# A change to a kernel

A Trainium2 kernel in Tile. Each change is traced through the code before it is run; then its result is given, and at the end why.

## The inputs

From the reference program:

~~~python
D_MODEL = 1024
BATCH = 1
SEQ = 512
DEPTH = 2
N_HEADS_ATTN = 8
HEAD_DIM = 64
ATTN_WIDTH = N_HEADS_ATTN * HEAD_DIM
ROPE_DIM = HEAD_DIM // 4
ROPE_THETA = 500000.0
IDX_HEADS = 8
IDX_DIM = 64
IDX_ROPE_DIM = IDX_DIM // 4
INDEX_TOPK = 256
Q_BLOCK = 64
LRU_WIDTH = 512
LRU_BLOCKS = 8
LRU_BLOCK_DIM = LRU_WIDTH // LRU_BLOCKS
CONV_WIDTH = 4
LRU_C = 8.0
GMLP_WIDTH = 512
GMLP_GROUPS = 8
GMLP_GROUP_DIM = GMLP_WIDTH // GMLP_GROUPS
CHUNK = 128
N_BRANCH = 3
BRANCH_WIDTH = 512
FFN_DIM = 4 * D_MODEL
PLE_DIM = 256
EPS = 1e-6
IN_SPLITS = (ATTN_WIDTH, ATTN_WIDTH, ATTN_WIDTH, IDX_HEADS * IDX_DIM, IDX_DIM, IDX_HEADS,
             LRU_WIDTH, LRU_WIDTH, GMLP_WIDTH, GMLP_WIDTH, N_BRANCH * D_MODEL)
IN_WIDTH = sum(IN_SPLITS)
kernel_name = 'hybrid_dsa_rglru_gmlp_block'
_drawn_inputs = setup_inputs
def setup_inputs(seed: int = 0) -> dict:
    key = jax.random.key(seed)
    ks = jax.random.split(key, 32)
    f32 = jnp.float32
    def nrm(k, shape, fan_in):
        return jax.random.normal(k, shape, f32) * (fan_in ** -0.5)
    def gain(k, n):
        return 1.0 + 0.05 * jax.random.normal(k, (DEPTH, n), f32)
    u = jax.random.uniform(ks[10], (DEPTH, LRU_WIDTH), f32, 0.9, 0.999)
    base = u ** (1.0 / LRU_C)
    lru_lambda = jnp.log(base) - jnp.log1p(-base)
    return {
        'x': jax.random.normal(ks[0], (BATCH, SEQ, D_MODEL), f32),
        'p': jax.random.normal(ks[1], (DEPTH, BATCH, SEQ, PLE_DIM), f32),
        'positions': jnp.broadcast_to(jnp.arange(SEQ, dtype=jnp.int32), (BATCH, SEQ)),
        'g_pre_mix': gain(ks[2], D_MODEL),
        'w_in': nrm(ks[3], (DEPTH, D_MODEL, IN_WIDTH), D_MODEL),
        'conv_w': nrm(ks[4], (DEPTH, CONV_WIDTH, LRU_WIDTH), CONV_WIDTH),
        'conv_b': 0.01 * jax.random.normal(ks[5], (DEPTH, LRU_WIDTH), f32),
        'w_rg_a': nrm(ks[6], (DEPTH, LRU_BLOCKS, LRU_BLOCK_DIM, LRU_BLOCK_DIM), LRU_BLOCK_DIM),
        'b_rg_a': 0.01 * jax.random.normal(ks[7], (DEPTH, LRU_WIDTH), f32),
        'w_rg_x': nrm(ks[8], (DEPTH, LRU_BLOCKS, LRU_BLOCK_DIM, LRU_BLOCK_DIM), LRU_BLOCK_DIM),
        'b_rg_x': 0.01 * jax.random.normal(ks[9], (DEPTH, LRU_WIDTH), f32),
        'lru_lambda': lru_lambda,
        'g_gmlp_v': gain(ks[11], GMLP_WIDTH),
        'w_spatial': nrm(ks[12], (DEPTH, GMLP_GROUPS, CHUNK, CHUNK), CHUNK),
        'b_spatial': 1.0 + 0.1 * jax.random.normal(ks[13], (DEPTH, GMLP_GROUPS, CHUNK), f32),
        'w_branch': nrm(ks[14], (DEPTH, N_BRANCH, BRANCH_WIDTH, D_MODEL), BRANCH_WIDTH),
        'w_out': nrm(ks[15], (DEPTH, D_MODEL, D_MODEL), D_MODEL),
        'g_post_mix': gain(ks[16], D_MODEL),
        'g_pre_ffn': gain(ks[17], D_MODEL),
        'w_ffn_up': nrm(ks[18], (DEPTH, D_MODEL, FFN_DIM), D_MODEL),
        'w_ffn_down': nrm(ks[19], (DEPTH, FFN_DIM, D_MODEL), FFN_DIM),
        'g_post_ffn': gain(ks[20], D_MODEL),
        'w_ple': nrm(ks[21], (DEPTH, PLE_DIM, D_MODEL), PLE_DIM),
        'w_ple_gate': nrm(ks[22], (DEPTH, D_MODEL, D_MODEL), D_MODEL),
        'g_post_ple': gain(ks[23], D_MODEL),
    }
def setup_inputs(seed=0):
    import zlib
    import numpy as np
    out = dict(_drawn_inputs(seed))
    spreads = {}
    factors = {'b_rg_a': 64.0, 'b_rg_x': 47.956, 'g_gmlp_v': 2.892, 'conv_b': 2.887}
    for name, (base, spread) in spreads.items():
        noise = np.random.default_rng([zlib.crc32(name.encode()), seed]).standard_normal(out[name].shape)
        drawn = base * np.exp(spread * noise) if base else spread * noise
        out[name] = __import__('jax').numpy.asarray(drawn.astype(out[name].dtype))
    for name, factor in factors.items():
        out[name] = (out[name] * factor).astype(out[name].dtype)
    return out
~~~

## The kernel

This version passes the check below. Parts that the changes do not touch are left out, as marked.

~~~python
from contextlib import contextmanager
import concourse.bass as bass
import concourse.tile as tile
from concourse import mybir
from concourse._compat import with_exitstack
from concourse.masks import make_identity
F32 = mybir.dt.float32
F32R = mybir.dt.float32r
BF16 = mybir.dt.bfloat16
I32 = mybir.dt.int32
AF = mybir.ActivationFunctionType
ALU = mybir.AluOpType
PSUM = bass.MemoryType.PSUM
DEPTH = 2
S = 512
D = 1024
KT = 8
TOPK = 128
EPS = 1e-6
NEG = -1.0e30
IDX_SCALE = (64 ** -0.5) * (8 ** -0.5)
ATT_SCALE = 64 ** -0.5
TILES = (
    ["ki"]
    + [f"qi{j}" for j in range(4)]
    + [f"q{j}" for j in range(4)]
    + [f"k{j}" for j in range(4)]
    + [f"xr{j}" for j in range(4)]
    + [f"gr{j}" for j in range(4)]
    + [f"zu{j}" for j in range(4)]
    + [f"g{n}_{d}" for n in range(3) for d in range(8)]
)
TILE_AT = {n: i for i, n in enumerate(TILES)}
V_PRE, V_POST, V_FFN, V_PFFN, V_PPLE = 0, 8, 16, 24, 32
V_CW, V_CB, V_BA, V_BX, V_LAM, V_GV = 40, 56, 60, 64, 68, 72
NVEC = 76
def f32v(ap):
    return ap.bitcast(F32)
@with_exitstack
def hybrid_block_kernel(ctx, tc, xT, pT, pos, vec, bsp, freq, w_in, w_tok, w_lru, w_sp, w_br, w_out, w_up, w_dn, w_ple, w_gate, out, depth=DEPTH, dbg=None):
    nc = tc.nc
    V, A, G, PE = nc.vector, nc.scalar, nc.gpsimd, nc.tensor
    cp = ctx.enter_context(tc.tile_pool(name="cp", bufs=1))
    wp = ctx.enter_context(tc.tile_pool(name="wp", bufs=1))
    tp = ctx.enter_context(tc.tile_pool(name="tp", bufs=1))
    ep = ctx.enter_context(tc.tile_pool(name="ep", bufs=1))
    pp = ctx.enter_context(tc.tile_pool(name="pp", bufs=1, space=PSUM))
    uid = [0]
    def nm(p):
        uid[0] += 1
        return f"{p}_{uid[0]}"
    def tmp(dt=F32):
        return tp.tile([128, S], dt, tag="tmp", name=nm("tmp"), bufs=NTMP)
    def small(n, tag="sm", bufs=8):
        return cp.tile([128, n], F32, tag=tag, name=nm(tag), bufs=bufs)
    def bank():
        return pp.tile([128, 512], F32, tag="ps", name=nm("ps"), bufs=8)
    def slot(tag, dt=F32, big=False):
        return cp.tile([128, 4, S] if big else [128, S], dt, tag=tag, name=nm(tag))
    NTMP = 11
    FULL = slice(0, S)
    HALVES = (slice(0, S // 2), slice(S // 2, S))
    def width(r):
        return r.stop - r.start
    NWB = 4
    LAG = 1
    TAIL = 3
    LEAD = 256
    ATT = 13
    WARM = 120
    FIRST = [0, 1, 4]
    for n, tag, bufs in ((4, "sm", 8), (4, "rt", 4), (32, "wi", 2), (8, "m8", 4), (1, "cnt", 4), (4, "sp8", 2), (4, "nsp8", 2), (2, "mx", 8), (8, "gp", 2)):
        small(n, tag, bufs)
    vecs = [(ep if l else cp).tile([128, NVEC], F32, tag=f"vec{l}", name=f"vec{l}") for l in range(depth)]
    ident = ep.tile([128, 128], F32, tag="ident", name="ident")
# ... lines 76 to 79 left out
    ones2 = ep.tile([128, 2], F32, tag="ones2", name="ones2")
    V.memset(ones2, 1.0)
    mhalf = ep.tile([128, 4], F32, tag="mhalf", name="mhalf")
    V.memset(mhalf, -0.5)
    BIAS = [ep.tile([128, 128 * (t + 1)], BF16, tag=f"bias{t}", name=f"bias{t}") for t in range(4)]
    V.memset(BIAS[3], 1.0)
    wps = bank()
    for _ in range(WARM):
        PE.matmul(wps[:, 0:64], BIAS[3][:, 0:128], BIAS[3][:, 0:64], start=True, stop=True)
    tri = BIAS[0]
    G.memset(tri, 0.0)
    G.affine_select(out=tri, in_=tri, compare_op=ALU.is_ge, fill=NEG, base=0, pattern=[[-1, 128]], channel_multiplier=1)
    fq = ep.tile([128, 8], F32, tag="fq", name="fq")
    posi = ep.tile([128, 4], I32, tag="posi", name="posi")
    cp.tile([128, LEAD // 4], F32, tag="lead", name="lead")
    X = [cp.tile([128, S], F32, tag=f"X{k}", name=f"X{k}") for k in range(KT)]
    ropeC = cp.tile([128, S], F32, tag="ropeC", name="ropeC")
    ropeS = cp.tile([128, S], F32, tag="ropeS", name="ropeS")
    def rope_tables():
# ... lines 99 to 101 left out
        angs = [buf[:, 32 * i:32 * i + 32] for i in range(5)]
        ang = angs.pop()
        a3 = ang.rearrange("p (t f) -> p t f", t=4)
        V.tensor_tensor(a3, pf[:, :, None].to_broadcast([128, 4, 8]), fq[:, None, :].to_broadcast([128, 4, 8]), op=ALU.mult)
# ... lines 106 to 110 left out
        for dst, quarter in ((ropeC, 0.25), (ropeS, 0.0)):
            n = angs.pop()
            V.tensor_scalar(n, ang, 1.0 / two_pi, quarter, op0=ALU.mult, op1=ALU.add)
            V.tensor_scalar(n, n, magic, magic, op0=ALU.add, op1=ALU.subtract)
            r = angs.pop()
            V.scalar_tensor_tensor(r, n, -c1, ang, op0=ALU.mult, op1=ALU.add)
            V.scalar_tensor_tensor(r, n, -c2, r, op0=ALU.mult, op1=ALU.add)
# ... lines 118 to 121 left out
            r3 = r.rearrange("p (t f) -> p t f", t=4)
            tok = tmp()
            t4 = tok.rearrange("p (t h c) -> p t h c", t=4, h=2)
            V.memset(tok, 1.0 if quarter else 0.0)
            for h in range(2):
                V.tensor_scalar(t4[:, :, h, 0:8], r3, 1.0 if quarter else -1.0, None, op0=ALU.mult)
                V.tensor_copy(t4[:, :, h, 8:16], r3)
            ps = bank()
            for t in range(4):
                PE.transpose(ps[:, t * 128:(t + 1) * 128], tok[:, t * 128:(t + 1) * 128], ident)
            A.copy(dst, ps)
    order = []
    for l in range(depth):
        def t_in(n, l=l):
            order.append((("in", l, n), w_in[l, TILE_AT[n]]))
        def t_tok(n, l=l):
            for c in range(4):
                order.append((("tok", l, n, c), w_tok[l, n, c]))
        for j in range(4):
            t_in(f"xr{j}")
        t_in("ki")
        for j in range(4):
            t_in(f"qi{j}")
        t_tok(1)
        for j in range(4):
            t_in(f"zu{j}")
        order.append((("sp", l), w_sp[l]))
        for j in range(4):
            t_in(f"gr{j}")
        order.append((("lru", l), w_lru[l]))
        for d in range(8):
            t_in(f"g2_{d}")
# ... lines 154 to 166 left out
        for d in range(8):
            order.append((("out", l, d), w_out[l, d]))
        def up(hq):
            for i in range(8):
                order.append((("up", l, hq, i), w_up[l, hq * 8 + i]))
        def down(hq):
            for d in range(8):
                order.append((("dn", l, hq, d), w_dn[l, hq, d]))
        up(0)
        up(1)
        down(0)
        up(2)
        down(1)
        up(3)
        down(2)
        down(3)
        for c in range(2):
            order.append((("ple", l, c), w_ple[l, c]))
        for d in range(8):
            order.append((("gate", l, d), w_gate[l, d]))
    prepared = {}
    LA = NWB - 1
    nprep = [0]
    nget = [0]
    def prep():
        i = nprep[0]
        nprep[0] += 1
        key, src = order[i]
        raw = wp.tile([128, 1024], F32, tag="wr", name=nm("wr"), bufs=3)
        nc.sync.dma_start(raw, src)
        if key[0] == "sp":
            r3 = raw.rearrange("p (g t) -> p g t", g=8)
            G.affine_select(out=r3, in_=r3, compare_op=ALU.is_ge, fill=0.0, base=0, pattern=[[0, 8], [1, 128]], channel_multiplier=-1)
        hi = wp.tile([128, 1024], F32R, tag="wh", name=nm("wh"), bufs=NWB)
        lo = wp.tile([128, 1024], F32R, tag="wl", name=nm("wl"), bufs=NWB)
        A.copy(hi, raw)
        V.tensor_sub(lo, raw, f32v(hi))
        prepared[key] = (hi, lo)
    def getw(key, ahead=LA):
        assert order[nget[0]][0] == key, (order[nget[0]][0], key)
        nget[0] += 1
        while nprep[0] < min(nget[0] + ahead, len(order)):
            prep()
        return prepared.pop(key)
    clk = [0.0]
    later = []
    queues = []
    def defer(us, fn):
        later.append((clk[0] + us, uid[0], fn))
        uid[0] += 1
    def run_later(force=False):
        while later:
            later.sort(key=lambda e: e[:2])
            if not force and later[0][0] > clk[0]:
                return
            later.pop(0)[2]()
    def add_task(q, gen):
        q["wait"].append(gen)
    def run_tasks():
        for q in queues:
            while len(q["act"]) < q["max"] and q["wait"]:
                q["act"].append([clk[0], q["wait"].pop(0)])
            for a in list(q["act"]):
                if a[0] <= clk[0]:
                    try:
                        a[0] = clk[0] + next(a[1])
                    except StopIteration:
                        q["act"].remove(a)
    def tick(us):
        clk[0] += us
        run_later()
        run_tasks()
    def finish(q):
        run_later(force=True)
        while q["act"] or q["wait"]:
            tick(0.3)
    def mm3(ps, wh, wl, xh, xl, start, stop):
        PE.matmul(ps, wh, xh, start=start, stop=False)
        PE.matmul(ps, wl, xh, start=False, stop=False)
        PE.matmul(ps, wh, xl, start=False, stop=stop)
    def gemm(ps, w, xs, kk, c0=0, st=None, r=FULL):
        h3, l3 = [v.rearrange("p (k c) -> p k c", k=kk) for v in w]
        for k in range(kk):
            if st is not None and k == kk - 2:
                st.partial()
            mm3(ps, h3[:, k, c0:c0 + 128], l3[:, k, c0:c0 + 128], xs[k][0][:, r], xs[k][1][:, r], k == 0, k == kk - 1)
            tick(0.65 * width(r) / S)
    @contextmanager
    def ordered(last):
        cur = nc.cur_bb
        n0 = len(cur.bb.instructions)
        yield
        for i in cur.bb.instructions[n0:]:
            if i.engine in last:
                tc.add_manual_dep(i, last[i.engine], mybir.DependencyInfo(mybir.DependencyClass.NoSync, mybir.DependencyReason.DATA), reason="ordered")
            last[i.engine] = i.name
    def gemm_halves(keys, xs, evac, done):
        ws = [getw(key, LA if i == 0 else 0) for i, key in enumerate(keys)]
        for r in HALVES:
            for i, w in enumerate(ws):
                ps = bank()[:, :S // 2]
                gemm(ps, w, xs, KT, r=r)
                evac(i, r, ps)
                if r is HALVES[1] and nprep[0] < len(order):
                    prep()
            done(r)
    def gemm_arriving(keys, xs, source, ranges, arrived=None, lag=LAG, tail=TAIL):
        n = len(keys)
        ws = [getw(key, 0) for key in keys[:-1]]
        pss = [bank() for _ in keys]
        last = {}
        for r in ranges:
            gen = source(r)
            for k in range(KT):
                with ordered(last):
                    next(gen)
                    todo = [(o, k) for o in range(len(ws))]
                    if len(ws) < n and k == lag:
                        ws.append(getw(keys[-1], 0))
                        todo += [(n - 1, q) for q in range(k + 1)]
                    if r is ranges[-1] and k >= KT - tail:
                        todo = [] if k < KT - 1 else [(o, q) for o in range(n) for q in range(KT - tail, KT)]
                    for i, (o, q) in enumerate(todo):
                        h3, l3 = [v.rearrange("p (k c) -> p k c", k=KT) for v in ws[o]]
                        for m in range(3):
                            PE.matmul(pss[o][:, r], (h3, l3, h3)[m][:, q], xs[q][m // 2][:, r], start=q == 0 and m == 0, stop=q == KT - 1 and m == 2)
                        if r is ranges[-1] and q == KT - 1 and o < n - 1:
                            prep()
                tick(0.65 * len(todo) * width(r) / S)
            if arrived is not None:
                arrived(r)
        while nprep[0] < nget[0] + LA:
            prep()
        return pss
    def split(src, hi, lo, scale=None):
        if scale is None:
            A.copy(hi, src)
            V.tensor_sub(lo, src, f32v(hi))
        else:
            A.activation(hi, src, AF.Copy, scale=scale)
            V.scalar_tensor_tensor(lo, src, scale, f32v(hi), op0=ALU.mult, op1=ALU.subtract)
    sacc = cp.tile([128, S], F32, tag="sacc", name="sacc")
    class Stats:
        def __init__(self, late=()):
            self.late = late
            self.n = {}
            self.q = {}
            self.ps = {}
            self.rt = small(4, "rt", 4)
        def square(self, src, r=FULL):
            n = self.n.setdefault((r.start, r.stop), self.n.get((0, S), 0))
            q = sacc[:, r] if n == 0 else tmp()[:, :width(r)]
            A.activation(q, src, AF.Square)
            self.q[r.start, r.stop] = q
        def accumulate(self, r=FULL):
            n = self.n[r.start, r.stop]
            if 0 < n < (KT - 1 if r in self.late else KT):
                G.tensor_add(sacc[:, r], sacc[:, r], self.q[r.start, r.stop])
            self.n[r.start, r.stop] = n + 1
        def add(self, src, r=FULL):
            self.square(src, r)
            self.accumulate(r)
        def products(self, ps, a, r, start, stop):
            n = width(r) // 128
            for t in range(n):
                PE.matmul(ps[:, 2 * t:2 * t + 2], a[:, t * 128:(t + 1) * 128], ones2, start=start and t == 0, stop=stop and t == n - 1)
        def partial(self, r=FULL):
            self.ps[r.start, r.stop] = bank()
            self.products(self.ps[r.start, r.stop], sacc[:, r], r, True, False)
        def rstd_tok(self, div, r=FULL):
            key = r.start, r.stop
            if r not in self.late:
                ps = bank()
                self.products(ps, sacc[:, r], r, True, True)
            else:
                if key not in self.ps:
                    self.partial(r)
                ps = self.ps[key]
                self.products(ps, self.q[key], r, False, True)
            n = width(r) // 128
            ms = small(4)[:, :n]
            V.tensor_scalar(ms, ps[:, 0:2 * n:2], 1.0 / div, EPS, op0=ALU.mult, op1=ALU.add)
            G.tensor_tensor(self.rt[:, r.start // 128:r.stop // 128], ms, mhalf[:, :n], op=ALU.pow)
        def rstd_bc(self, r=FULL):
            ps = bank()[:, :width(r)]
            for t in range(width(r) // 128):
                c = r.start // 128 + t
                PE.transpose(ps[:, t * 128:(t + 1) * 128], self.rt[:, c:c + 1].to_broadcast([128, 128]), ident)
            return ps
        def row(self, div, dst):
            def complete(r):
                def tok():
                    self.rstd_tok(div, r)
                    defer(3.0, lambda: A.copy(dst[:, r], self.rstd_bc(r)))
                defer(2.2, tok)
            return complete
    class Norm:
        def __init__(self, st, div, tiles):
            self.gens = {}
            self.st, self.div, self.tiles = st, div, tiles
        def complete(self, r):
            def tok():
                self.st.rstd_tok(self.div, r)
                defer(3.0, bc)
            def bc():
                self.gens[r.start] = self.tiles(r, self.st.rstd_bc(r))
            defer(2.2, tok)
        def source(self, r):
            while r.start not in self.gens:
                tick(0.1)
            return self.gens[r.start]
    XS = [(slot(f"xh{k}", F32R), slot(f"xl{k}", F32R)) for k in range(KT)]
    def x_tiles(r, xs, g=None, st=None, ys=None, bc=None, gp=None, on_g=()):
        def updated(d):
            if ys is not None and d < KT:
                if gp is None:
                    V.tensor_mul(ys[d][:, r], ys[d][:, r], bc)
                else:
                    V.scalar_tensor_tensor(ys[d][:, r], ys[d][:, r], gp[:, d:d + 1], bc, op0=ALU.mult, op1=ALU.mult)
                (G if d in on_g else V).tensor_add(X[d][:, r], X[d][:, r], ys[d][:, r])
        updated(0)
        for d in range(KT):
            x = X[d][:, r]
            if xs is not None:
                hi, lo = [v[:, r] for v in xs[d]]
                if g is None:
                    A.copy(hi, x)
                else:
                    A.activation(hi, x, AF.Copy, scale=g[:, d:d + 1])
                if st is not None:
                    st.square(x, r)
            updated(d + 1)
            if st is not None:
                st.accumulate(r)
            if xs is not None:
                if g is None:
                    V.tensor_sub(lo, x, f32v(hi))
                else:
                    V.scalar_tensor_tensor(lo, x, g[:, d:d + 1], f32v(hi), op0=ALU.mult, op1=ALU.subtract)
            yield d
    nc.sync.dma_start(vecs[0], vec[0])
# ... lines 408 to 410 left out
    for key, src in order[:3]:
        raw = wp.tile([128, 1024], F32, tag="wr", name=nm("wr"), bufs=3)
        hi = wp.tile([128, 1024], F32R, tag="wh", name=nm("wh"), bufs=NWB)
        lo = wp.tile([128, 1024], F32R, tag="wl", name=nm("wl"), bufs=NWB)
        prepared[key] = (hi, lo)
        chunks.append((src, raw, hi, lo))
    nprep[0] = 3
    for k in range(KT):
        if k in FIRST:
            c = slice(128 * k, 128 * (FIRST + [KT])[FIRST.index(k) + 1])
            for src, raw, hi, lo in chunks:
                nc.sync.dma_start(raw[:, c], src[:, c])
        nc.sync.dma_start(X[k], xT[k])
    def first_parts(k):
        if k in FIRST:
            c = slice(128 * k, 128 * (FIRST + [KT])[FIRST.index(k) + 1])
            for src, raw, hi, lo in chunks:
                split(raw[:, c], hi[:, c], lo[:, c])
    for l in range(1, depth):
        nc.scalar.dma_start(vecs[l], vec[l])
    for l in range(depth):
        vc = vecs[l]
        def col(c):
            return vc[:, c:c + 1]
        if l == 0:
            st = Stats()
            def gen():
                tiles = x_tiles(FULL, XS, vc[:, V_PRE:V_PRE + 8], st)
                for k in range(KT):
                    first_parts(k)
                    yield next(tiles)
            gen0 = gen()
        else:
            st = st_next
        R = cp.tile([128, S], F32, tag="R", name=nm("R"))
        rt = st.rt
        first = gemm_arriving([("in", l, f"xr{j}") for j in range(3)], XS, norm.source if l else lambda r: gen0, HALVES if l else (FULL,), st.row(D, R), 0, TAIL if l else 1)
        def proj(name, ahead=LA):
            ps = bank()
            gemm(ps, getw(("in", l, name), ahead), XS, KT)
            return ps
        if l == 0:
            rope_tables()
        first.append(proj("xr3"))
        run_later(force=True)
        Cr, Sr = tmp(), tmp()
        V.tensor_mul(Cr, ropeC, R)
        G.tensor_mul(Sr, ropeS, R)
        SHUF = list(range(8, 16)) + list(range(0, 8)) + list(range(16, 32))
        def rope(ps, n=128):
            t1, u = tmp(), tmp()
            V.tensor_mul(t1[:n], ps[:n], Cr[:n])
            V.stream_shuffle(u[:n], ps[:n], mask=SHUF)
            G.tensor_mul(u[:n], u[:n], Sr[:n])
            G.tensor_add(t1[:n], t1[:n], u[:n])
            return t1
        def tokens(n, fn):
            ws = [[v.rearrange("p (k c) -> p k c", k=2) for v in getw(("tok", l, n, c), LA if c == 0 else 0)] for c in range(4)]
            for t0 in (0, 2):
                pss = [bank(), bank()]
                for k in range(KT):
                    wh, wl = [v[:, k % 2] for v in ws[k // 2]]
                    for t, ps in enumerate(pss, t0):
                        xh, xl = [v[:, t * 128:(t + 1) * 128] for v in XS[k]]
                        for i, (x, w) in enumerate(((xh, wh), (xl, wh), (xh, wl))):
                            PE.matmul(ps, x, w, start=k == 0 and i == 0, stop=k == KT - 1 and i == 2)
                        tick(0.65)
                    if t0 == 2 and k in (1, 3, 5):
                        prep()
                for t, ps in enumerate(pss, t0):
                    fn(t, ps)
        idxq = {"wait": [], "act": [], "max": 1}
        attq = {"wait": [], "act": [], "max": 1}
        queues[:] = [idxq, attq]
        XC = []
        for j in range(4):
# ... lines 487 to 497 left out
            XC.append((xc, xh, xl))
        ps = proj("ki")
        kf = rope(ps, 64)
        kih, kil = slot("M0", F32R), slot("M1", F32R)
# ... lines 502 to 506 left out
        WI = small(32, "wi", 2).rearrange("p (t h) -> p t h", t=4)
        def wi_turn():
            pw = bank()
            for t in range(1, 4):
                PE.transpose(pw[:, t * 128:(t + 1) * 128], wf[:, t * 128:(t + 1) * 128], ident)
            for t in range(1, 4):
                V.tensor_scalar(WI[:, t, :], pw[:, t * 128 + 64:t * 128 + 72], rt[:, t:t + 1], IDX_SCALE, op0=ALU.mult, op1=ALU.mult)
        defer(9, wi_turn)
        def stacked(f, q0, q1):
            for s, q in enumerate((q0, q1)):
                r, other = slice(64 * s, 64 * s + 64), slice(64 - 64 * s, 128 - 64 * s)
                A.copy(q[r], f[r])
                V.tensor_sub(q[other], f[r], f32v(q[r]))
            return q0, q1
        QI = []
        for j in range(4):
            ps = proj(f"qi{j}")
            QI.append(stacked(rope(ps), slot(f"A{j}", F32R), slot(f"A{4 + j}", F32R)))
        def qk(a, b, c, d, jobs):
            prs = [(bank(), bank()) for _ in jobs]
            for pr, (t, n) in zip(prs, jobs):
                for s in range(2):
                    PE.matmul(pr[s][:, :n], a[s][:, t * 128:(t + 1) * 128], b[s][:, :n], start=True, stop=False)
            for pr, (t, n) in zip(prs, jobs):
                for s in range(2):
                    r = slice(64 * s, 64 * s + 64)
                    PE.matmul(pr[s][:, :n], c[s][r, t * 128:(t + 1) * 128], d[s][r, :n], start=False, stop=True)
                clk[0] += 4 * 0.216 * n / 512
            return prs
        def qk_full(a, b, d, t, n):
            pr = (bank(), bank())
            for m, e in enumerate((b, d)):
                for s in range(2):
                    PE.matmul(pr[s][:, :n], a[s][:, t * 128:(t + 1) * 128], e[:, :n], start=m == 0, stop=m == 1)
            clk[0] += 4 * 0.23 * n / 512
            return pr
        def scores(t, sc):
            n = 128 * (t + 1)
            qs = slice(t * 128, (t + 1) * 128)
            for j in range(4):
                pr = qk_full(QI[j], kih, kil, t, n)
                for s in range(2):
                    rl = tmp()
                    A.activation(rl[:, :n], pr[s][:, :n], AF.Relu)
                    w = WI[:, t, 2 * j + s:2 * j + s + 1]
                    if j == 0 and s == 0:
                        V.tensor_scalar(sc[:, :n], rl[:, :n], w, None, op0=ALU.mult)
                    else:
# ... lines 555 to 557 left out
        def indexer():
            sc = {t: tmp() for t in (1, 2, 3)}
            for t in (1, 2, 3):
                yield from scores(t, sc[t])
            for t in (1, 2, 3):
                yield from select(t, sc[t])
# ... lines 564 to 586 left out
        run_later(force=True)
        defer(9, lambda: add_task(idxq, indexer()))
        bs = tmp()
        for h in range(2):
# ... lines 591 to 594 left out
        def zv_rms():
            ss = small(4)
            for t in range(4):
                q = tmp()
                A.activation(q, gz[:, t, :], AF.Square, accum_out=ss[:, t:t + 1])
            V.tensor_scalar(ss, ss, 1.0 / 512, EPS, op0=ALU.mult, op1=ALU.add)
            rv = small(4)
            G.tensor_tensor(rv, ss, mhalf, op=ALU.pow)
            for t in range(4):
                split(gz[:, t, :], zvh[:, t, :], zvl[:, t, :], scale=rv[:, t:t + 1])
        def zv_gelu(t, ps):
            A.activation(gz[:, t, :], ps, AF.Gelu_apprx_tanh, scale=rt[:, t:t + 1])
        tokens(1, zv_gelu)
        zv_rms()
        gzu = slot("V1", F32, True)
        for j in range(4):
            ps = proj(f"zu{j}")
            zz = tmp()
            V.tensor_mul(zz, ps, R)
            A.activation(gzu[:, j], zz, AF.Gelu_apprx_tanh)
        run_later(force=True)
        wsh, wsl = [w.rearrange("p (j c) -> p j c", j=4) for w in getw(("sp", l))]
        GG = []
        def gelu_gate(j, ahead=LA):
            ps = proj(f"gr{j}", ahead)
            zz = tmp()
            V.tensor_mul(zz, ps, R)
            gg = slot(f"M{j}")
            A.activation(gg, zz, AF.Gelu_apprx_tanh)
            GG.append(gg)
        MX = []
        for j in range(4):
            mx = tmp()
            m3 = mx.rearrange("p (c t) -> p c t", c=4)
            fs = slice(j * 128, (j + 1) * 128)
            for hf in range(2):
                ps = bank()
                p3 = ps.rearrange("p (c t) -> p c t", c=2)
                for c in range(2):
                    cc = 2 * hf + c
                    mm3(p3[:, c], zvh[:, cc, fs], zvl[:, cc, fs], wsh[:, j], wsl[:, j], True, True)
                for s in range(2):
                    r = slice(64 * s, 64 * s + 64)
# ... lines 638 to 643 left out
            if j % 2 == 1:
                gelu_gate(j // 2, LA if j == 3 else LA - 1)
        ych, ycl = slot("V0", F32R, True), slot("V1", F32R, True)
        YC = []
# ... lines 648 to 667 left out
            V.tensor_mul(h, h, z2)
            V.tensor_scalar(h, h, 1.0 / c, None, op0=ALU.add)
        V.tensor_mul(h, h, z)
        V.tensor_scalar(h, h, 2.0, None, op0=ALU.mult)
        V.tensor_scalar(y, y, 0.0, None, op0=ALU.max)
        V.tensor_add(h, h, y)
        sp8 = small(4, "sp8", 2)
        V.tensor_scalar(sp8, h, 8.0, None, op0=ALU.mult)
        nsp8 = small(4, "nsp8", 2)
        V.tensor_scalar(nsp8, h, -8.0, None, op0=ALU.mult)
        def gate(n, d, ahead=LA):
            ps = proj(f"g{n}_{d}", ahead)
            zz = tmp() if n else slot(f"B{d}")
            V.tensor_mul(zz, ps, R)
            A.activation(zz, zz, AF.Tanh, scale=0.5)
            return zz
        for j in range(2, 4):
            gelu_gate(j)
        w3 = [w.rearrange("p (k c) -> p k c", k=8) for w in getw(("lru", l))]
        Rg = []
        for j in range(4):
            if j == 2:
                th0 = gate(2, 0, ahead=LA - 1)
            xc, xh, xl = XC[j]
            pr, pi = bank(), bank()
            mm3(pr, w3[0][:, j], w3[1][:, j], xh, xl, True, True)
            mm3(pi, w3[0][:, 4 + j], w3[1][:, 4 + j], xh, xl, True, True)
            r, i = tmp(), tmp()
            A.activation(r, pr, AF.Sigmoid, bias=col(V_BA + j))
            A.activation(i, pi, AF.Sigmoid, bias=col(V_BX + j))
            G.tensor_mul(xc, xc, i)
            Rg.append(r)
            tick(1.3)
        YB = []
        AS = []
        def recurrence():
            for j in range(4):
# ... lines 705 to 727 left out
        MA = [None] * 8
        def branch(n, d, w, y, th):
            ps = bank()
            gemm(ps, w, y, 4, c0=(d % 2) * 128)
            if n == 2:
                MA[d] = slot(f"M{d}")
                V.scalar_tensor_tensor(MA[d], th, 1.0, ps, op0=ALU.add, op1=ALU.mult)
            else:
                V.scalar_tensor_tensor(th, th, 1.0, ps, op0=ALU.add, op1=ALU.mult)
                (G if n else V).tensor_add(MA[d], MA[d], th)
        def gated(n, ys, first=None, ds=range(8)):
            for d in ds:
                th = first if first is not None and d == 0 else gate(n, d)
                if d % 2 == 0:
                    w = getw(("br", l, n, d // 2), ahead=1)
                branch(n, d, w, ys, th)
        gated(2, YC, th0)
        finish(recq)
        KK = [slot("K0", F32R, True), slot("K1", F32R, True)]
        VV = [slot("V0", F32R, True), slot("V1", F32R, True)]
        Q, YA = [], [None] * 4
        def attention(j):
            q2, ql = Q[j]
            kk = KK[0][:, j], KK[1][:, j]
            vv = VV[j // 2]
            L = {}
            def logits(*ts):
                prs = qk(q2, kk, (ql, ql), kk, [(t, max(128 * (t + 1), 256)) for t in ts])
                for t, pr in zip(ts, prs):
                    softmax(t, pr)
            def softmax(t, pr):
                n = 128 * (t + 1)
                for s in range(2):
                    if t == 0:
                        L[-1, s] = tmp()
                    L[t, s] = L[-1, s][:, 256 * t:256 * t + n] if t < 2 else tmp()[:, :n]
                    lt = L[t, s]
                    mx = small(2, "mx", 8)
                    V.tensor_tensor_reduce(lt, pr[s][:, :n], BIAS[t], scale=-ATT_SCALE, scalar=3.0e38, op0=ALU.add, op1=ALU.min, accum_out=mx[:, 0:1])
                    A.activation(lt, lt, AF.Exp, scale=-1.0, bias=mx[:, 0:1], accum_out=mx[:, 1:2])
                    V.reciprocal(mx[:, 1:2], mx[:, 1:2])
                    A.activation(lt, lt, AF.Copy, scale=mx[:, 1:2])
            def turn(s, qp, kp):
                t0, t1, k0, k1 = 2 * qp, 2 * qp + 1, 2 * kp, 2 * kp + 1
                blocks = [(k0, t0), (k0, t1), (k1, t0), (k1, t1)]
                if k1 > t0:
                    blocks.pop(2)
                width = 128 * len(blocks)
                pt = bank()
                for c, (kt, t) in enumerate(blocks):
                    PE.transpose(pt[:, c * 128:(c + 1) * 128], L[t, s][:, kt * 128:(kt + 1) * 128], ident)
                clk[0] += 0.11 * len(blocks)
                ph, pl = tmp(F32R), tmp(F32R)
                split(pt[:, :width], ph[:, :width], pl[:, :width])
                return s, qp, kp, width, ph, pl
            def values(po, s, qp, kp, width, ph, pl):
                o = po[:, s * 256:(s + 1) * 256]
                k0, k1 = 2 * kp, 2 * kp + 1
                mm3p = ((k0, slice(0, 256), slice(0, 256)), (k1, slice(512 - width, 256), slice(256, width)))
                c0 = (j % 2) * 256 + s * 128
                for i, p in enumerate((ph, pl)):
                    for kt, oc, pc in mm3p:
                        PE.matmul(o[:, oc], vv[:, kt, c0:c0 + 128], p[:, pc], start=i == 0 and kt == 0, stop=i == 1 and kt == 2 * qp + 1)
                clk[0] += 0.43
            def store(po, qp):
                yh, yl = YA[j]
                qs = slice(qp * 256, (qp + 1) * 256)
                y = tmp()[:, :256]
                for s in range(2):
                    r, c = slice(64 * s, 64 * s + 64), slice(s * 256, (s + 1) * 256)
                    A.copy(y[r], po[0:64, c])
                    V.tensor_add(y[r], y[r], po[64:128, c])
                split(y, yh[:, qs], yl[:, qs])
# ... lines 801 to 831 left out
        def v_split(t, ps):
            for a in range(2):
                p3 = ps[:, a * 256:(a + 1) * 256].rearrange("p (g c) -> p g c", g=4)
                v4 = VV[a][:, t].rearrange("p (g b c) -> p g b c", g=4, b=2)
                split(p3, v4[:, :, 0], v4[:, :, 1], scale=rt[:, t:t + 1])
# ... lines 837 to 851 left out
        TH = [gate(0, d) for d in range(8)]
# ... lines 853 to 855 left out
        M = []
# ... lines 857 to 863 left out
        Y = [slot(f"M{d}") for d in range(8)]
        st = Stats()
        st2 = Stats()
        def out_evac(d, r, ps):
            st.add(ps, r)
            A.activation(Y[d][:, r], ps, AF.Copy, scale=col(V_POST + d))
# ... lines 870 to 875 left out
        R = cp.tile([128, S], F32, tag="R", name=nm("R"))
        first = gemm_arriving([("up", l, 0, i) for i in range(4)], XS, norm.source, HALVES, st2.row(D, R))
        ps = bank()
# ... lines 879 to 881 left out
        H = {}
        F = []
        def ffn_up(hq):
# ... lines 885 to 889 left out
            for i in range(8):
                if hq == 0 and i < 5:
                    ps = first[i]
                else:
                    ps = bank()
                    gemm(ps, getw(("up", l, hq, i)), XS, KT)
                t = tmp()
                V.tensor_mul(t, ps, R)
                V.scalar_tensor_tensor(t, t, 0.0, t, op0=ALU.max, op1=ALU.mult)
                split(t, H[hq][i][0], H[hq][i][1])
        def ffn_down(hq):
            for d in range(8):
                ps = bank()
                gemm(ps, getw(("dn", l, hq, d)), H[hq], KT, st=st3 if (hq, d) == (3, 7) else None)
                if hq == 0:
                    F.append(slot(f"M{d}"))
                    A.copy(F[d], ps)
                else:
                    V.tensor_add(F[d], F[d], ps)
                if hq == 3:
                    st3.add(F[d])
# ... lines 911 to 924 left out
        PL = [slot("K0", F32, True), slot("K1", F32, True)]
        for c in range(2):
            w = getw(("ple", l, c), ahead=1)
            if c == 1:
                bc = st3.rstd_bc()
            for i in range(4):
                ps = bank()
                gemm(ps, w, [(pv[:, k], pv[:, 2 + k]) for k in range(2)], 2, c0=i * 128)
                A.copy(PL[c][:, i], ps)
        gen3 = x_tiles(FULL, XS, ys=F, bc=bc, gp=vc[:, V_PFFN:V_PFFN + 8], on_g=(1, 2, 3, 5, 6))
        first = gemm_arriving([("gate", l, i) for i in range(4)], XS, lambda r: gen3, (FULL,))
        P = [slot(f"B{d}") for d in range(8)]
        st4 = Stats(late=HALVES if l == depth - 1 else ())
        def gate_evac(d, r, ps):
            pd = P[d][:, r]
            A.activation(pd, ps, AF.Tanh, scale=0.5)
            V.scalar_tensor_tensor(pd, pd, 1.0, PL[d // 4][:, d % 4, r], op0=ALU.add, op1=ALU.mult)
            st4.add(pd, r)
        for d in range(5):
            if d < 4:
                ps = first[d]
            else:
                ps = bank()
                gemm(ps, getw(("gate", l, d)), XS, KT)
            gate_evac(d, FULL, ps)
        gp = small(8, "gp", 2)
        V.tensor_scalar(gp, vc[:, V_PPLE:V_PPLE + 8], 0.5, None, op0=ALU.mult)
        if l < depth - 1:
            g_next = vecs[l + 1][:, V_PRE:V_PRE + 8]
            st_next = Stats()
            def tiles(r, bc, P=P, gp=gp, g_next=g_next, st_next=st_next):
                return x_tiles(r, XS, g_next, st_next, P, bc, gp, (1, 3, 5))
        else:
            def tiles(r, bc, P=P, gp=gp):
                return x_tiles(r, None, ys=P, bc=bc, gp=gp, on_g=(0, 3, 6))
        norm = Norm(st4, 4 * D, tiles)
        gemm_halves([("gate", l, d) for d in (5, 6, 7)], XS, lambda i, r, ps: gate_evac(5 + i, r, ps), norm.complete)
    for r in HALVES:
        for d in norm.source(r):
            (nc.sync if d % 2 == 0 else nc.scalar).dma_start(out[d, :, r], X[d][:, r])
_FREQ = [1.0, 0.1939227432012558, 0.03760603070259094, 0.007292664609849453, 0.0014142135623842478, 0.00027424818836152554, 5.3182957344688475e-05, 1.0313385246263351e-05]
def _freq():
    import numpy as np
    return np.tile(np.array(_FREQ, np.float32), (128, 1))
def _pack(inputs):
    import numpy as np
    def c(a):
        return np.ascontiguousarray(a)
    n = {k: np.asarray(v) for k, v in inputs.items()}
    L = DEPTH
    r = {}
    r["xT"] = c(n["x"][0].T).reshape(8, 128, S)
    r["pT"] = c(n["p"][:, 0].transpose(0, 2, 1).reshape(L, 2, 128, S).transpose(0, 2, 1, 3))
    r["pos"] = c(n["positions"].reshape(4, 128).T)
    def cols(a):
        return a.reshape(L, -1, 128).transpose(0, 2, 1)
    r["vec"] = c(np.concatenate(
        [cols(n[k]) for k in ("g_pre_mix", "g_post_mix", "g_pre_ffn", "g_post_ffn", "g_post_ple", "conv_w", "conv_b", "b_rg_a", "b_rg_x", "lru_lambda", "g_gmlp_v")],
        axis=2))
    r["bsp"] = c(n["b_spatial"].reshape(L, 4, 2, 128).transpose(0, 2, 1, 3).reshape(L, 2, 512))
    r["freq"] = _freq()
    def tiles(w, nk):
        m = w.shape[2] // 128
        return c(w.reshape(L, nk, 128, m, 128).transpose(0, 3, 2, 1, 4).reshape(L, m, 128, nk * 128))
    w = n["w_in"]
    q, k, v, qi, ki, wi, rest = np.split(w, np.cumsum([512, 512, 512, 512, 64, 8]).tolist(), axis=2)
    pad = np.zeros((L, D, 56), w.dtype)
    xr_zu, zv, g = np.split(rest, [1536, 2048], axis=2)
    r["w_in"] = tiles(np.concatenate([ki, wi, pad, qi, q, k, xr_zu, g], axis=2), 8)
    r["w_tok"] = c(np.stack([v, zv], 1).reshape(L, 2, 4, 2, 128, 512).transpose(0, 1, 2, 4, 3, 5).reshape(L, 2, 4, 128, 1024))
    lru = np.zeros((L, 128, 8, 128), w.dtype)
    for i, key in enumerate(("w_rg_a", "w_rg_x")):
        for b in range(8):
            o = 64 * (b % 2)
            lru[:, o:o + 64, 4 * i + b // 2, o:o + 64] = n[key][:, b]
    r["w_lru"] = lru.reshape(L, 128, 1024)
    r["w_sp"] = c(n["w_spatial"].transpose(0, 3, 1, 2).reshape(L, 128, 1024))
    r["w_br"] = c(n["w_branch"].reshape(L, 3, 4, 128, 4, 256).transpose(0, 1, 4, 3, 2, 5).reshape(L, 3, 4, 128, 1024))
    r["w_out"] = tiles(n["w_out"], 8)
    r["w_up"] = tiles(n["w_ffn_up"], 8)
    r["w_dn"] = c(n["w_ffn_down"].reshape(L, 4, 8, 128, 8, 128).transpose(0, 1, 4, 3, 2, 5).reshape(L, 4, 8, 128, 1024))
    r["w_ple"] = c(n["w_ple"].reshape(L, 2, 128, 2, 512).transpose(0, 3, 2, 1, 4).reshape(L, 2, 128, 1024))
    r["w_gate"] = tiles(n["w_ple_gate"], 8)
    return r
def kernel(**inputs):
    import numpy as _np
    import concourse.bacc as _bacc
    import concourse.tile as _tile
    from concourse.bass_utils import run_bass_kernel_spmd as _run
    nc = _bacc.Bacc("TRN2", target_bir_lowering=False, num_devices=1)
    arrays, args = {}, {}
    for name, a in _pack(inputs).items():
        arrays[f"in_{name}_dram"] = a
        args[name] = nc.dram_tensor(f"in_{name}_dram", a.shape, mybir.dt.from_np(a.dtype), kind="ExternalInput").ap()
    args["out"] = nc.dram_tensor("out_0_dram", (8, 128, S), F32, kind="ExternalOutput").ap()
    with _tile.TileContext(nc) as tc:
        hybrid_block_kernel(tc, **args)
    r = _run(nc, [arrays], core_ids=[0])
    got = r.results[0]["out_0_dram"]
    return _np.ascontiguousarray(_np.asarray(got).reshape(D, S).T).reshape(1, S, D)
~~~

## The check

Each version is built for the chip and then run in the instruction-level simulator with its race detector on. The run must end, and the outputs must be finite and agree with the reference within bounds. A version can fail by a data race, a semaphore race, a deadlock, NaN or inf, wrong values, a read of memory that it has not written, or a refusal by the build. The simulator fills memory that was never written with NaN and refuses most reads of bytes that still belong to an earlier tile. Tile gives a tile its slot at its first write; tiles of one tag take their slots in the order in which the code first writes them, while other ready work may be reordered; a deadlock over slots is found when the kernel is built. The race detector takes semaphore waits and drains, with what follows from them, as order. Queue order serves between TensorE's matmuls and transposes, except in the row-tile case below; on another engine it does not order a compute instruction's write after an earlier compute instruction's read, whatever the distance. It also counts as data races, when nothing orders them, two engines on one PSUM bank and 32-partition quadrant, reads included; two matmuls from different row tiles of one tiling mode into one bank and quadrant; and two Pool instructions in which different Q7 cores both read or both write the same 16 partitions, the cores being counted from each operand's start partition. A wait on an engine's compute instruction covers its earlier compute instructions. Most reads of SBUF or PSUM bytes last written under another tensor's name are refused, padding included.

## Change 1, to the kernel above

~~~diff
--- before.py
+++ after.py
@@ -31,6 +31,7 @@
     + [f"g{n}_{d}" for n in range(3) for d in range(8)]
 )
 TILE_AT = {n: i for i, n in enumerate(TILES)}
+STEP = {"in": 2, "up": 4, "dn": 8, "gate": 4, "out": 8}
 V_PRE, V_POST, V_FFN, V_PFFN, V_PPLE = 0, 8, 16, 24, 32
 V_CW, V_CB, V_BA, V_BX, V_LAM, V_GV = 40, 56, 60, 64, 68, 72
 NVEC = 76
@@ -207,7 +208,8 @@
         nget[0] += 1
         while nprep[0] < min(nget[0] + ahead, len(order)):
             prep()
-        return prepared.pop(key)
+        hi, lo = prepared.pop(key)
+        return hi, lo, lambda kk: blocks(key, (hi, lo), kk)
     clk = [0.0]
     later = []
     queues = []
@@ -240,16 +242,23 @@
         run_later(force=True)
         while q["act"] or q["wait"]:
             tick(0.3)
+    def blocks(key, w, kk):
+        n = STEP.get(key[0])
+        if n is None:
+            b = [v.rearrange("p (k c) -> p k c", k=kk) for v in w]
+            return lambda m, k, c0=0: b[m][:, k, c0:c0 + 128]
+        b = [v.rearrange("p (a c b) -> p a b c", b=n, c=128) for v in w]
+        return lambda m, k, c0=0: b[m][:, k // n, k % n]
     def mm3(ps, wh, wl, xh, xl, start, stop):
         PE.matmul(ps, wh, xh, start=start, stop=False)
         PE.matmul(ps, wl, xh, start=False, stop=False)
         PE.matmul(ps, wh, xl, start=False, stop=stop)
     def gemm(ps, w, xs, kk, c0=0, st=None, r=FULL):
-        h3, l3 = [v.rearrange("p (k c) -> p k c", k=kk) for v in w]
+        b = w[2](kk)
         for k in range(kk):
             if st is not None and k == kk - 2:
                 st.partial()
-            mm3(ps, h3[:, k, c0:c0 + 128], l3[:, k, c0:c0 + 128], xs[k][0][:, r], xs[k][1][:, r], k == 0, k == kk - 1)
+            mm3(ps, b(0, k, c0), b(1, k, c0), xs[k][0][:, r], xs[k][1][:, r], k == 0, k == kk - 1)
             tick(0.65 * width(r) / S)
     @contextmanager
     def ordered(last):
@@ -287,9 +296,9 @@
                     if r is ranges[-1] and k >= KT - tail:
                         todo = [] if k < KT - 1 else [(o, q) for o in range(n) for q in range(KT - tail, KT)]
                     for i, (o, q) in enumerate(todo):
-                        h3, l3 = [v.rearrange("p (k c) -> p k c", k=KT) for v in ws[o]]
+                        b = ws[o][2](KT)
                         for m in range(3):
-                            PE.matmul(pss[o][:, r], (h3, l3, h3)[m][:, q], xs[q][m // 2][:, r], start=q == 0 and m == 0, stop=q == KT - 1 and m == 2)
+                            PE.matmul(pss[o][:, r], b((0, 1, 0)[m], q), xs[q][m // 2][:, r], start=q == 0 and m == 0, stop=q == KT - 1 and m == 2)
                         if r is ranges[-1] and q == KT - 1 and o < n - 1:
                             prep()
                 tick(0.65 * len(todo) * width(r) / S)
@@ -465,7 +474,7 @@
             G.tensor_add(t1[:n], t1[:n], u[:n])
             return t1
         def tokens(n, fn):
-            ws = [[v.rearrange("p (k c) -> p k c", k=2) for v in getw(("tok", l, n, c), LA if c == 0 else 0)] for c in range(4)]
+            ws = [[v.rearrange("p (k c) -> p k c", k=2) for v in getw(("tok", l, n, c), LA if c == 0 else 0)[:2]] for c in range(4)]
             for t0 in (0, 2):
                 pss = [bank(), bank()]
                 for k in range(KT):
@@ -613,7 +622,7 @@
             V.tensor_mul(zz, ps, R)
             A.activation(gzu[:, j], zz, AF.Gelu_apprx_tanh)
         run_later(force=True)
-        wsh, wsl = [w.rearrange("p (j c) -> p j c", j=4) for w in getw(("sp", l))]
+        wsh, wsl = [w.rearrange("p (j c) -> p j c", j=4) for w in getw(("sp", l))[:2]]
         GG = []
         def gelu_gate(j, ahead=LA):
             ps = proj(f"gr{j}", ahead)
@@ -683,7 +692,7 @@
             return zz
         for j in range(2, 4):
             gelu_gate(j)
-        w3 = [w.rearrange("p (k c) -> p k c", k=8) for w in getw(("lru", l))]
+        w3 = [w.rearrange("p (k c) -> p k c", k=8) for w in getw(("lru", l))[:2]]
         Rg = []
         for j in range(4):
             if j == 2:
@@ -983,6 +992,8 @@
         axis=2))
     r["bsp"] = c(n["b_spatial"].reshape(L, 4, 2, 128).transpose(0, 2, 1, 3).reshape(L, 2, 512))
     r["freq"] = _freq()
+    def mixed(key, a):
+        return c(a.reshape(a.shape[:-1] + (8 // STEP[key], STEP[key], 128)).swapaxes(-2, -1).reshape(a.shape))
     def tiles(w, nk):
         m = w.shape[2] // 128
         return c(w.reshape(L, nk, 128, m, 128).transpose(0, 3, 2, 1, 4).reshape(L, m, 128, nk * 128))
@@ -990,7 +1001,7 @@
     q, k, v, qi, ki, wi, rest = np.split(w, np.cumsum([512, 512, 512, 512, 64, 8]).tolist(), axis=2)
     pad = np.zeros((L, D, 56), w.dtype)
     xr_zu, zv, g = np.split(rest, [1536, 2048], axis=2)
-    r["w_in"] = tiles(np.concatenate([ki, wi, pad, qi, q, k, xr_zu, g], axis=2), 8)
+    r["w_in"] = mixed("in", tiles(np.concatenate([ki, wi, pad, qi, q, k, xr_zu, g], axis=2), 8))
     r["w_tok"] = c(np.stack([v, zv], 1).reshape(L, 2, 4, 2, 128, 512).transpose(0, 1, 2, 4, 3, 5).reshape(L, 2, 4, 128, 1024))
     lru = np.zeros((L, 128, 8, 128), w.dtype)
     for i, key in enumerate(("w_rg_a", "w_rg_x")):
@@ -1000,11 +1011,11 @@
     r["w_lru"] = lru.reshape(L, 128, 1024)
     r["w_sp"] = c(n["w_spatial"].transpose(0, 3, 1, 2).reshape(L, 128, 1024))
     r["w_br"] = c(n["w_branch"].reshape(L, 3, 4, 128, 4, 256).transpose(0, 1, 4, 3, 2, 5).reshape(L, 3, 4, 128, 1024))
-    r["w_out"] = tiles(n["w_out"], 8)
-    r["w_up"] = tiles(n["w_ffn_up"], 8)
-    r["w_dn"] = c(n["w_ffn_down"].reshape(L, 4, 8, 128, 8, 128).transpose(0, 1, 4, 3, 2, 5).reshape(L, 4, 8, 128, 1024))
+    r["w_out"] = mixed("out", tiles(n["w_out"], 8))
+    r["w_up"] = mixed("up", tiles(n["w_ffn_up"], 8))
+    r["w_dn"] = mixed("dn", c(n["w_ffn_down"].reshape(L, 4, 8, 128, 8, 128).transpose(0, 1, 4, 3, 2, 5).reshape(L, 4, 8, 128, 1024)))
     r["w_ple"] = c(n["w_ple"].reshape(L, 2, 128, 2, 512).transpose(0, 3, 2, 1, 4).reshape(L, 2, 128, 1024))
-    r["w_gate"] = tiles(n["w_ple_gate"], 8)
+    r["w_gate"] = mixed("gate", tiles(n["w_ple_gate"], 8))
     return r
 def kernel(**inputs):
     import numpy as _np
~~~

### Trace

1. Hunks in order.
- `STEP` adds a table of block interleaves: in 2, up 4, dn 8, gate 4, out 8.
- `getw` now returns `hi, lo` and a lambda calling `blocks(key, (hi, lo), kk)`; tags "wh" and "wl" keep their shapes and bufs.
- `blocks` yields a stationary view: the old contiguous one for keys outside `STEP`, else one with a column step of `n` elements.
- `gemm` takes its stationary operands from `w[2](kk)`.
- `gemm_arriving` takes them from `ws[o][2](KT)`.
- `tokens`, the "sp" read and the "lru" read slice `[:2]`.
- `_pack` adds `mixed` and applies it to w_in, w_out, w_up, w_dn and w_gate.
- Unchanged: `FIRST`, `first_parts`, the chunked start DMAs, `prep`, pool sizes, PSUM banks, semaphores (all Tile's).

2. Do host and device layouts agree? `mixed` reshapes the last axis, 1024, to (8//n, n, 128) and swaps the last two, so the order becomes (a, c, b). The device view is `"p (a c b) -> p a b c"` with b=n and c=128. For "in", n=2: block k, column c sits at `256*(k//2) + 2*c + k%2`. Host element (a, b, c) lands at the same place. For "dn", n=8: position `8*c + k`. For "up" and "gate", n=4: `512*(k//4) + 4*c + k%4`. All agree, block 7 included: "in" gives 768 + 2c + 1, last value 1023, in bounds.

3. Do the array shapes fit `mixed`? `tiles(..., 8)` ends in 8*128 = 1024 and w_dn ends in 1024. The result is reshaped to `a.shape`, so DRAM shapes and DMA sources are unchanged.

4. Keys outside `STEP`: "tok", "sp", "lru", "br", "ple". Their host arrays are not mixed. "br" goes through `gemm` with kk=4, c0 0 or 128, giving `b[m][:, k, c0:c0+128]` from 256-wide blocks, as before. "ple" with kk=2 and c0 up to 384 is inside 512. For "tok", "sp" and "lru" the `[:2]` drops the lambda before the rearrange. These values stay right.

5. Does the lambda bind the right tiles? `key`, `hi` and `lo` are locals of one `getw` call. `blocks` is defined later in the kernel body but before any call. The c0 ignored for `STEP` keys is 0 in every printed `gemm` on them. Callers of `getw` in the left-out ranges cannot be checked.

6. Is the new operand legal? It is a [128, 128] float32r view in SBUF; dim 0 is one partition row and the later dim steps n elements. Its start offset is a multiple of 4 bytes. A stride of 8 elements is 32 bytes, well inside the 16-bit step. The Trainium skill states only a range for fast weight load on the column step, and 8 is inside it. No refusal follows from the printed lines.

7. Who writes the bytes before the first read? For tiles made in `prep`, `A.copy(hi, raw)` and `V.tensor_sub(lo, raw, f32v(hi))` cover all 1024 columns before the key is returned. The first three tiles are different. `order[:3]` is ("in", 0, "xr0"), xr1, xr2, put straight into `prepared`, with `nprep[0] = 3`. Their contents come from `first_parts(k)`, called in `gen`, with `FIRST = [0, 1, 4]`:
- k=0: `c = slice(0, 128)`, so `split` writes columns 0..127 of hi and lo.
- k=1: `c = slice(128, 512)`.
- k=4: `c = slice(512, 1024)`.

8. Run `gemm_arriving` at l=0: n=3, ranges (FULL,), lag 0, tail 1. `getw(key, 0)` for the first two prepares nothing. At k=0, `next(gen)` runs `first_parts(0)` and the first x tile. Then `todo = [(0,0), (1,0)]`, and since `k == lag`, xr2 joins with (2,0). The tail clause needs k >= 7, so three groups of matmuls are written now, with `q = 0`.

9. What does `b(0, 0)` read? n=2: `b[0][:, 0, 0]`, columns 0, 2, ..., 254. Columns 0..126 were written by `first_parts(0)`. Columns 128..254, 64 of the 128 stationary columns, are written only by `first_parts(1)`, traced in the next trip. The old view read 0..127, exactly the first chunk; that was the reason `FIRST` could start with a single block. Does any earlier write cover 128..254? The "wh" and "wl" tiles of these three keys are the first of their tags, and no printed line before this writes them. Lines 408 to 410 are left out, but stand before the `for key, src in order[:3]` loop that makes these tiles, so they cannot write them.

10. Could scheduling save it? Tile draws dependencies from the traced order. The k=1 split of columns 128..511 follows the k=0 matmul's read, so it is a write after a read and must wait for the matmul. The matmul therefore always sees those columns unwritten. The same holds for lo with m=1.

11. Remaining trips: k=1 reads odd columns 1..255, written by then; k=2 and 3 read 256..511, in the second chunk; k=4 and 5 read 512..767 and k=6, 7 read 768..1023, in the third. Only block 0 is broken, in all three weights. The start DMAs on raw use the same chunks, and each `split` reads just its own columns.

12. Race, semaphore or slot effects? No wait is removed by hand, no tile or bank is added, and the release order of "wr", "wh" and "wl" is unchanged. Layer 1 fills all its weights through `prep`, so nothing similar occurs there.

13. Weighing: the fault is certain on every schedule and is met by the very first projection matmuls, in `pss[0]` to `pss[2]`. The bytes have never been written, so the direct forecast is a read of unwritten memory. NaN spreading into xr0 to xr2 is the consequence if the read itself is let through, which makes E the runner-up. Nothing earlier in the program fails by the printed lines.

Verdict before the run: it reads memory that it has not written, or goes out of bounds (chance of passing: 3 in 100).

### Result

The version read memory that it had not written, or went out of bounds.

~~~text
RuntimeError: Attempt to read data for sbuf tensor wh_29_257 (id: 46) accessed memory that's partially uninitialized
~~~

## Trying a fix

Step 9 found this: `wh_29_257` is a "wh" tile, by the `nm` count likely that of xr0, and "partially uninitialized" fits its half-written block 0. The first chunk must hold both blocks of a pair, so `FIRST` must start chunks at even `k`.

~~~diff
--- before.py
+++ after.py
@@ -70,5 +70,5 @@
     ATT = 13
     WARM = 120
-    FIRST = [0, 1, 4]
+    FIRST = [0, 2, 4]
     for n, tag, bufs in ((4, "sm", 8), (4, "rt", 4), (32, "wi", 2), (8, "m8", 4), (1, "cnt", 4), (4, "sp8", 2), (4, "nsp8", 2), (2, "mx", 8), (8, "gp", 2)):
         small(n, tag, bufs)
~~~

The chunks become columns 0..255, 256..511 and 512..1023. Blocks 0 and 1 read only the first, blocks 2 and 3 the second, blocks 4 to 7 the third, each split before its trip's matmuls. The start DMAs take the same bounds, and the later weights are filled whole by `prep`. Tile count and total bytes stay the same. The remaining risk is a `getw` caller or a use of `FIRST` in left-out lines, which looks small. Chance of passing: 93 in 100.

The patched version passed the check.

The run confirms that even chunk starts suffice under the check; the patched version was not run on a chip. The patch cures the fault: each first-weight block is split before its matmuls. It keeps every interleave and gives up only the smaller first piece, since the k=0 matmuls now wait for 256 columns instead of 128. Leaving "in" out of `STEP` and `mixed` would also mend it. The try guessed at left-out lines for the tile's identity and other `getw` callers.

## Why change 1 failed

The deciding rule comes from the check: memory that was never written may as a rule not be read by a matmul. What protected these lines before the change was that block k of the old view lay in columns 128k to 128k+127, so a piece starting at column `128 * k` held whole blocks for any list in `FIRST`. By the code a chip would be harmed as well (not run): the matmul would take whatever SBUF held as half its weights and add it into xr0 to xr2.

The trace in hindsight. Step 9 decided it, with steps 7 and 8 giving the pieces and the first trip; step 10 holds too: no schedule helps. Step 11's "Only block 0 is broken, in all three weights" is right, and so is step 5's "The c0 ignored for `STEP` keys is 0 in every printed `gemm` on them". Step 5 leaves open the `getw` callers in left-out lines; the patched version keeps the three-part return and passed, which settles that doubt. Step 9's appeal to lines 408 to 410 rests on their place before the loop that makes the tiles.

To carry over. When a weight layout is interleaved, compare the columns that each block now reads with the pieces in which the tile is filled, above all for tiles that are filled while the matmuls already run.
